# Four-layer network with attention, Hyena convolution and pooling mixers, float32

A Trainium2 kernel in raw Bass, and a series of changes to it. Each change is traced through the code, then its result is given.

The kernel keeps the activations in the eight `XT` cells and runs four layers over them: two with attention, one with attention and a Hyena-style filter done by transform matmuls, and one with windowed pooling. Each float32 operand of the large matmuls is split into a high and a low part, by ScalarE and VectorE, and TensorE sums three products per pair in PSUM. An `Engine` object holds one semaphore per compute engine, and `run` makes every instruction wait for the engine's own previous one as well as for the tokens it is given. A `Cell` carries a `full` token for its readers and a `free` token for its next writer, and a `Landing` counts DMA completions in steps of 16. `new_phase` makes VectorE, ScalarE and GpSimd wait for all compute counts so far before buffers are given to the next phase.

## The inputs

The reference program's inputs, by name, type and shape:

~~~text
x: float32 [1, 512, 1024]
c: float32 [1, 1024]
ctx: float32 [1, 256, 1024]
c_ctx: float32 [1024]
w_mod: float32 [2, 1024, 6144]
b_mod: float32 [2, 6144]
w_in: float32 [2, 1024, 1440]
sink_a: float32 [2, 4]
q_norm_b: float32 [2, 64]
k_norm_b: float32 [2, 64]
mla_q_norm: float32 [2, 256]
mla_kv_norm: float32 [2, 128]
w_uq: float32 [2, 256, 768]
w_uk: float32 [2, 128, 512]
w_uv: float32 [2, 128, 512]
w_out: float32 [2, 1024, 1024]
ln1_g: float32 [2, 1024]
ln1_b: float32 [2, 1024]
w_fc1: float32 [2, 1024, 4096]
w_fc2: float32 [2, 4096, 1024]
ln2_g: float32 [2, 1024]
ln2_b: float32 [2, 1024]
c_2: float32 [1, 1024]
ctx_2: float32 [1, 256, 1024]
c_ctx_2: float32 [1024]
ada_w_2: float32 [2, 1024, 6144]
ada_b_2: float32 [2, 6144]
norm1_g_2: float32 [2, 1024]
norm2_g_2: float32 [2, 1024]
mix_w_in_2: float32 [1, 1024, 3072]
mix_b_in_2: float32 [1, 3072]
mix_w_out_2: float32 [1, 1024, 1024]
mix_b_out_2: float32 [1, 1024]
lam_q1_2: float32 [1, 64]
lam_k1_2: float32 [1, 64]
lam_q2_2: float32 [1, 64]
lam_k2_2: float32 [1, 64]
subln_g_2: float32 [1, 128]
hy_conv_w_2: float32 [1, 3, 1536]
hy_conv_b_2: float32 [1, 1536]
hy_pos_w1_2: float32 [1, 33, 64]
hy_pos_b1_2: float32 [1, 64]
hy_freq1_2: float32 [1, 64]
hy_pos_w2_2: float32 [1, 64, 64]
hy_pos_b2_2: float32 [1, 64]
hy_freq2_2: float32 [1, 64]
hy_pos_w3_2: float32 [1, 64, 1024]
hy_bias_2: float32 [1, 512]
pool_w_2: float32 [1, 4, 256, 256]
pool_scale_2: float32 [1, 1024]
mlp_w1_2: float32 [2, 1024, 4096]
mlp_w2_2: float32 [2, 4096, 1024]
final_g_2: float32 [1024]
~~~

## The kernel

This version passes the check below. Parts that the changes do not touch are left out, as marked.

~~~python
from contextlib import ExitStack
import numpy as np
import concourse.bass as bass
from concourse import mybir
from concourse.alu_op_type import AluOpType as ALU
F32 = mybir.dt.float32
F32R = mybir.dt.float32r
ACT = mybir.ActivationFunctionType
AX = mybir.AxisListType
P = 128
NT = 512
NC = 256
T = NT + NC
NK = 8
EPS = 1e-6
SUB_EPS = 1e-5
ALPHA = 4 ** 0.25
LAM_INIT = 0.2
MAGIC = 12582912.0
PI2 = (6.28125, 0.0019350051879882812, 3.0199159819e-7)
PI = 3.1415925
BOTH = ((0, NT, 0), (NT, NC, 1))
LAT = ((0, NT, 0),)
MARKS = []
# ... lines 25 to 46 left out
VEC, NV = columns()
MATS = ("ident", "R64", "R32", "Rax", "bones", "ones")
class Engine:
    def __init__(self, eng, sem):
        self.eng, self.sem, self.n, self.seen = eng, sem, 0, {}
    def wait(self, *tokens):
        for t in tokens:
            if isinstance(t, list):
                self.wait(*t)
            elif t is not None and self.seen.get(t[0].name, 0) < t[1]:
                self.eng.wait_ge(*t)
                self.seen[t[0].name] = t[1]
    def run(self, f, *tokens):
        self.wait(*tokens)
        if self.n:
            self.wait((self.sem, self.n))
        return self.count(f(self.eng))
    def run_free(self, f, *tokens):
        self.wait(*tokens)
        return self.count(f(self.eng))
    def count(self, ins):
        self.n += 1
        ins.then_inc(self.sem, 1)
        return (self.sem, self.n)
class Landing:
    def __init__(self, sem):
        self.sem, self.n = sem, 0
    def on(self, ins):
        self.n += 16
        ins.then_inc(self.sem, 16)
        return (self.sem, self.n)
class Cell:
    def __init__(self, ap):
        self.ap, self.full, self.free = ap[:], None, None
def program(nc, din, out, plan, dbg=None):
    ctx = ExitStack()
    count = [0]
    def sb(stack, shape, dt=F32):
        count[0] += 1
        return stack.enter_context(nc.sbuf_tensor(f"t{count[0]}", shape, dt))
    def cells(stack, n, shape):
        return [Cell(sb(stack, shape)) for _ in range(n)]
    def sem(name):
        return ctx.enter_context(nc.semaphore(name))
    PE = Engine(nc.tensor, sem("s_pe"))
    V = Engine(nc.vector, sem("s_dve"))
    A = Engine(nc.scalar, sem("s_act"))
    G = Engine(nc.gpsimd, sem("s_pool"))
    SP = Engine(nc.sync, None)
    def tt(o, a, b, op, *w, on=V):
        return on.run(lambda e: e.tensor_tensor(o, a, b, op), *w)
    def ts(o, a, s1, op0, s2, op1, *w, on=V):
        return on.run(lambda e: e.tensor_scalar(o, a, s1, s2, op0, op1), *w)
    def stt(o, a, s, b, op0, op1, *w):
        return V.run(lambda e: e.scalar_tensor_tensor(o, a, s, b, op0, op1), *w)
    def vcopy(o, a, *w):
        return V.run(lambda e: e.tensor_copy(o, a), *w)
    def recip(o, a, *w):
        return V.run(lambda e: e.reciprocal(o, a), *w)
    def reduce(o, a, op, *w, axis=AX.X):
        return V.run(lambda e: e.tensor_reduce(o, a, axis, op), *w)
    def memset(o, x, *w, on=G):
        return on.run(lambda e: e.memset(o, x), *w)
    def actf(f, o, a, *w, bias=0.0, scale=1.0, accum=None):
        if accum is not None:
            return A.run(lambda e: e.activation(o, a, f, bias=bias, scale=scale, accum_out=accum), *w)
        return A.run(lambda e: e.activation(o, a, f, bias=bias, scale=scale), *w)
    def acopy(o, a, *w, scale=1.0):
        return actf(ACT.Copy, o, a, *w, scale=scale)
    def split(hi, lo, src, *w):
        t = acopy(hi, src, *w)
        return [t, tt(lo, src, hi.bitcast(F32), ALU.subtract, t, *w)]
    def mm(o, a, b, start, stop):
        return nc.tensor.matmul(o, a, b, start=start, stop=stop)
    XTt = sb(ctx, [P, NK, T])
    XT = [Cell(XTt[:, k, :]) for k in range(NK)]
    NR, NS = 4, 3
# ... lines 124 to 137 left out
    BK = [ctx.enter_context(nc.psum_tensor(f"bank{i}", [P, 1024], F32)) for i in range(4)]
# ... lines 139 to 141 left out
    def mat(n):
        return mats[:, MATS.index(n), :]
    def v(name, i=0, n=1, rows=P):
        return vec[0:rows, VEC[name] + i:VEC[name] + i + n]
    def new_phase(name=None):
        MARKS.append((name, int(nc.get_next_instruction_name().split("-")[1])))
        for e in (V, A, G):
            e.wait(*[(x.sem, x.n) for x in (PE, V, A, G) if x.n])
    first = Landing(sem("s_vec"))
    rest = Landing(sem("s_rest"))
    outs = Landing(sem("s_outs"))
    vec_in = first.on(nc.scalar.dma_start(vec[:, :], din["vec"]))
    mats_in = Landing(sem("s_mats")).on(nc.scalar.dma_start(mats[:, :, :], din["mats"]))
    for dst, src in ((XTt[:, :, :], din["xT"]), (tabs[:, :, :], din["tabs"][:, 0:4, :]),
                     (sinks[:, :], din["sink_a"]), (band[:, :], din["band"]), (alt_t[:, :], din["alt"])):
        rest_in = rest.on(nc.scalar.dma_start(dst, src))
    for x in XT:
        x.full = rest_in
    tabs_in = rest_in
    def store(dst, src, *w):
        SP.wait(*w)
        return outs.on(nc.sync.dma_start(dst, src))
    def load(name, pairs, *w):
        A.wait(*w)
        land = Landing(sem(name))
        for dst, src in pairs:
            t = land.on(nc.scalar.dma_start(dst, src))
        return t
# ... lines 170 to 187 left out
    def take(key):
        i = len(order)
        order.append(key)
        if plan is None:
            load_tile(i, key)
            split_tile(i)
        else:
            assert plan[i] == key
            while ahead[0] < min(i + NS, len(plan)):
                split_tile(ahead[0])
                ahead[0] += 1
        PE.wait(halves[i])
        return i, whi[:, i % NS, :], wlo[:, i % NS, :]
    def last_use(i, ins):
        taken[i] = PE.count(ins)
        return taken[i]
# ... lines 204 to 208 left out
    for s in range(2):
        src = small[:, 16 * s:16 * s + 16].rearrange("p (v k) -> p v k", v=2)
        halfv = csp[:, s, :, :].rearrange("p k (v h) -> p h v k", h=2)
        csp_in = split(halfv[:, 0], halfv[:, 1], src, silu)
    memset(small[:, 40:41], EPS)
    eps_in = memset(small[:, 41:42], SUB_EPS)
    for l in range(2):
        five = vec[:, VEC[f"q_norm_b{l}"]:VEC[f"q_norm_b{l}"] + 5]
        ts(five, five, 2.0, ALU.mult, 1.0, ALU.mult)
    A.wait(eps_in)
    grow = Cell(growt[:, :])
    mod = [{} for _ in range(4)]
    mod_free = {}
    queue = [(L, g, kk) for L in range(4) for g in range(12) for kk in range(4)]
    queue.reverse()
    pending = []
    def finish_group():
        if not pending:
            return
        L, g = pending.pop()
        PE.wait(mats_in, grow.full, b6.free)
        for j in range(4):
            ins = nc.tensor.transpose(b6.ap[:, 4 * j:4 * j + 4], growt[:, P * j:P * j + P], mat("ident")[0:4, 0:4])
        turned = PE.count(ins)
        grow.free = [turned]
        dst = modt[L % 2][:, 4 * g:4 * g + 4, :]
        src = b6.ap[:, 0:16].rearrange("p (j v h) -> p j v h", v=2, h=2)
        t = reduce(dst, src, ALU.add, turned, mod_free.get(L))
        b6.free = [t]
        bias = v(("b_mod", "ada_b")[L // 2] + str(L % 2), 4 * g, 4)
        one = 1.0 if g in (2, 3, 8, 9) else 0.0
        for s in range(2):
            t = stt(dst[:, :, s], dst[:, :, s], one, bias, ALU.add, ALU.add, t)
        mod[L][g] = t
    def fill(n, upto):
        while n and queue and queue[-1][0] <= upto:
            L, g, kk = queue.pop()
            if kk == 1:
                finish_group()
            i, hi, lo = take(("mod%d" % L, 4 * g + kk))
            PE.wait(csp_in, b7.free)
            for j in range(2):
                for w in (hi, lo):
                    ins = mm(b7.ap[0:4, :], csp[:, L // 2, 2 * kk + j, :], w[:, 512 * j:512 * j + 512],
                             kk == 0 and j == 0 and w is hi, kk == 3 and j == 1 and w is lo)
            t = last_use(i, ins)
            if kk == 3:
                grow.full = acopy(growt[:, :], b7.ap[0:4, :], t, grow.free)
                b7.free = [grow.full]
                pending.append((L, g))
            n -= 1
    def need_mod(L, g):
        while g not in mod[L]:
            if pending and pending[-1] == (L, g):
                finish_group()
            else:
                fill(1, L)
        return mod[L][g]
    def mcol(L, part, k, s):
        return modt[L % 2][:, 8 * part + k, s:s + 1]
    def mod_tok(L, part):
        return [need_mod(L, 2 * part), need_mod(L, 2 * part + 1)]
# ... lines 271 to 287 left out
    def make_h(tmp, Hh, Hl, ranges, gcol, scol, w, source, update=None):
        n = sum(r[1] for r in ranges)
        Hw = []
        for s in range(NK + 2):
            if s < NK:
                b = tmp[s % 3]
                x, made, cell = source(s)
                for o, m, i in ranges:
                    t = ts(b.ap[:, o:o + m], x[:, o:o + m], gcol(s, i), ALU.mult, scol(s, i), ALU.add,
                           made, b.free, w, on=G)
                    h = actf(ACT.Identity, Hh[:, s, o:o + m], x[:, o:o + m], made, w, scale=gcol(s, i), bias=scol(s, i))
                b.full = cell.free = [t, h]
                Hw.append([h])
            if s >= 2:
                k = s - 2
                b = tmp[k % 3]
                t = tt(Hl[:, k, 0:n], b.ap[:, 0:n], Hh[:, k, 0:n].bitcast(F32), ALU.subtract, b.full)
                if update:
                    XT[k].full = update(k, b.full)
                    XT[k].free = None
                b.free = [t]
                Hw[k].append(t)
        return Hw
# ... lines 311 to 316 left out
    def ones_sum(src, w, ranges, start, stop, which="ones"):
        PE.wait(w)
        if start:
            PE.wait(ps[2].free)
        for o, n, _ in ranges:
            ins = mm(ps[2].ap[:, o:o + n], mat(which), src[:, o:o + n], start, stop)
        t = PE.count(ins)
        if stop:
            ps[2].full = t
        return t
    def epsc(e):
        return {EPS: small[:, 40:41], SUB_EPS: small[:, 41:42]}[e]
    def inverse_root(dst, n, scale, eps):
        t = actf(ACT.Sqrt, dst.ap[:, 0:n], ps[2].ap[:, 0:n], ps[2].full, dst.free, scale=scale, bias=epsc(eps))
        ps[2].free = [t]
        dst.full = recip(dst.ap[:, 0:n], dst.ap[:, 0:n], t)
    def sharp_root(dst, n, scale, eps, a, b):
        d, x, y, p = dst.ap[:, 0:n], a[:, 0:n], b[:, 0:n], ps[2].ap[:, 0:n]
        t = actf(ACT.Sqrt, d, p, ps[2].full, dst.free, scale=scale, bias=epsc(eps))
# ... lines 336 to 340 left out
        dst.full = recip(d, y, t)
    def center(mean, sq, rstd, ranges, upto, nfill):
        n = sum(r[1] for r in ranges)
        mean.full = acopy(mean.ap[:, 0:n], ps[2].ap[:, 0:n], ps[2].full, scale=1.0 / 1024)
        ps[2].free = [mean.full]
        for k in range(NK):
            x, q = XT[k], sq[k % 3]
            x.full = tt(x.ap[:, 0:n], x.ap[:, 0:n], mean.ap[:, 0:n], ALU.subtract, mean.full, x.full, x.free)
            q.full = actf(ACT.Square, q.ap[:, 0:n], x.ap[:, 0:n], x.full, q.free)
            x.free = [q.full]
            q.free = [ones_sum(q.ap, q.full, ranges, k == 0, k == NK - 1)]
        fill(nfill, upto)
        inverse_root(rstd, n, 1.0 / 1024, EPS)
    def ln_source(rstd, n, g, b):
        def source(k, _):
            x = XT[k]
# ... lines 357 to 361 left out
    def ln_h(L, n, sh, scl, g, b):
        mt = mod_tok(L, scl) + mod_tok(L, sh)
        for i in range(2 if n > NT else 1):
            m = modt[L % 2][:, 8 * scl:8 * scl + 8, i]
            tt(small[:, 8 * i:8 * i + 8], m, v(g, 0, 8), ALU.mult, mt)
            t = tt(small[:, 16 + 8 * i:24 + 8 * i], m, v(b, 0, 8), ALU.mult)
            tt(small[:, 16 + 8 * i:24 + 8 * i], small[:, 16 + 8 * i:24 + 8 * i], modt[L % 2][:, 8 * sh:8 * sh + 8, i],
               ALU.add, t)
        ts(small[:, 48:56], v(g, 0, 8), ALPHA, ALU.mult, 1.0, ALU.mult)
        return ts(small[:, 56:64], v(b, 0, 8), ALPHA, ALU.mult, 1.0, ALU.mult)
    def ln_make_h(tmp, Hh, Hl, ranges, rstd, w):
        n = sum(r[1] for r in ranges)
        def source(k):
            x = XT[k]
            x.full = tt(x.ap[:, 0:n], x.ap[:, 0:n], rstd.ap[:, 0:n], ALU.mult, rstd.full, x.full, x.free)
            return x.ap, x.full, x
        def update(k, read):
            x = XT[k].ap[:, 0:n]
            return actf(ACT.Identity, x, x, read, w, scale=small[:, 48 + k:49 + k], bias=small[:, 56 + k:57 + k])
        return make_h(tmp, Hh, Hl, ranges, lambda k, i: small[:, 8 * i + k:8 * i + k + 1],
                      lambda k, i: small[:, 16 + 8 * i + k:17 + 8 * i + k], w, source, update)
    def mlp(L, name, ranges, Hh, Hl, Hw, upto, tail):
        n = sum(r[1] for r in ranges)
        with ExitStack() as s:
            Ah, Al = sb(s, [P, NK, n], F32R), sb(s, [P, NK, n], F32R)
            r1, r2 = cells(s, 2, [P, n]), cells(s, 2, [P, n])
            Aw = [None] * NK
            for q in range(4):
                for m in range(NK):
                    acc = dense((name + "fc1", 8 * q + m), Hh, Hl, Hw, ranges)
                    a, b = r1[m % 2], r2[m % 2]
                    a.full = actf(ACT.Relu, a.ap[:, 0:n], acc.ap[:, 0:n], acc.full, a.free)
                    acc.free = [a.full]
                    b.full = tt(b.ap[:, 0:n], a.ap[:, 0:n], a.ap[:, 0:n], ALU.mult, a.full, b.free)
                    a.free = [b.full]
                    Aw[m] = split(Ah[:, m, :], Al[:, m, :], b.ap[:, 0:n], b.full, acc.full)
                    b.free = Aw[m]
                    if m % 4 != 3:
                        fill(1, upto)
                gt = mod_tok(L, 5)
                for m in range(NK):
                    acc = dense((name + "fc2", 8 * q + m), Ah, Al, Aw, ranges)
                    add_gated(acc, m, L, 5, ranges, gt)
                    if q == 3:
                        tail(m)
                    if m % 4 != 3:
                        fill(1, upto)
        new_phase(f"mlp{L}")
    def attend(name, groups, upto, every, Yh, Yl, post=None, lam=None):
        with ExitStack() as s:
            Pb = cells(s, 4, [P, 2, 384])
            E0 = cells(s, 2, [P, 2, 384]) if lam else None
            PT = cells(s, 2, [P, 2, 3, 256])
# ... lines 415 to 421 left out
            def scores(g, c, j, S):
                PE.wait(S.free, g["qw"], g["kw"])
                for r, (k0, n) in enumerate(g["regions"]):
                    ins = mm(S.ap[:, 512 * r:512 * r + n], g["q"](c, j), g["k"](j)[:, k0:k0 + n], True, True)
                S.full = PE.count(ins)
            def soft(g, c, S, p):
                u = state[0] % 6
                state[0] += 1
                row = st[:, u, :]
                Sv = S.ap.rearrange("p (r n) -> p r n", r=2)
                t = S.full
                if g.get("mask"):
                    t = tt(Sv[:, 0, 0:384], Sv[:, 0, 0:384], g["mask"](c), ALU.add, t, rest_in)
                vs, es = view(Sv, g["regions"]), view(p.ap, g["regions"])
                n = len(vs)
                for i, x in enumerate(vs):
                    axis = AX.XY if len(x.shape) == 3 and x.shape[1] > 1 else AX.X
                    one = n == 1 and g.get("sink") is None
                    t = reduce(row[:, 7:8] if one else row[:, i:i + 1], x, ALU.max, t, stat_free.get(u), axis=axis)
                if g.get("sink") is not None:
                    t = ts(row[:, 7:8], row[:, 0:1], row[:, n - 1:n], ALU.max, g["sink"], ALU.max, t, rest_in)
                t = ts(row[:, 7:8], row[:, 7:8], -1.0, ALU.mult, 1.0, ALU.mult, t)
                yield
                sums = []
                for i, (x, y) in enumerate(zip(vs, es)):
                    sums.append(actf(ACT.Exp, y, x, t, p.free, bias=row[:, 7:8], accum=row[:, 3 + i:4 + i]))
                S.free = [sums[-1]]
                p.full = sums[-1]
                if g.get("sink") is not None:
                    sums.append(actf(ACT.Exp, row[:, 3 + n:4 + n], g["sink"], t, bias=row[:, 7:8]))
                yield row, sums, u
            def inverse(row, sums, u):
                total = row[:, 3:4]
                if len(sums) > 1:
                    total = row[:, 6:7]
                    sums = [reduce(total, row[:, 3:3 + len(sums)], ALU.add, sums)]
                return row[:, 7:8], recip(row[:, 7:8], total, sums), u
            def turn_over(g, jc, p, pt):
                T2 = ps[2]
                PE.wait(p.full, T2.free)
# ... lines 462 to 491 left out
            def behind():
                g, gi, jc, p = made.pop(0)
                turn_over(g, jc, p, PT[gi % 2])
                while to_av:
                    av(*to_av.pop(0))
                if jc == len(g["cs"]) - 1:
                    to_av.append((g, PT[gi % 2]))
            def norm():
                g, gi, jc, p, *parts = raised.pop(0)
                if lam is None:
                    r, t, u = inverse(*parts[0])
                    for x in view(p.ap, g["regions"]):
                        p.full = ts(x, x, r, ALU.mult, 1.0, ALU.mult, t, on=G)
                    stat_free[u] = p.full
                else:
                    e0 = parts[2]
                    r0, t0, u0 = inverse(*parts[0])
                    r1, t1, u1 = inverse(*parts[1])
                    scaled = ts(e0.ap, e0.ap, r0, ALU.mult, 1.0, ALU.mult, t0, on=G)
                    t1 = tt(r1, r1, lam[0], ALU.mult, t1, lam[1])
                    p.full = stt(p.ap, p.ap, r1, e0.ap, ALU.mult, ALU.add, t1, scaled)
                    e0.free = [p.full]
                    stat_free[u0] = stat_free[u1] = p.full
                made.append((g, gi, jc, p))
            for ui, (g, gi, jc, c) in enumerate(units):
                p = Pb[ui % 4]
                if lam is None:
                    S = ps[ui % 2]
                    scores(g, c, 0, S)
                    one = soft(g, c, S, p)
                    next(one)
                    if len(made) == 2:
                        behind()
                    now = (g, gi, jc, p, next(one))
                else:
                    e0 = E0[ui % len(E0)]
                    scores(g, c, 0, ps[0])
                    one, two = soft(g, c, ps[0], e0), soft(g, c, ps[1], p)
                    next(one)
                    if len(made) == 2:
                        behind()
                    part0 = next(one)
                    scores(g, c, 1, ps[1])
                    next(two)
                    now = (g, gi, jc, p, part0, next(two), e0)
                if raised:
                    norm()
                raised.append(now)
                if ui % every == every - 1:
                    fill(1, upto)
            norm()
# ... lines 543 to 554 left out
    COS64, SIN64, COS32, SIN32 = (tabs[:, i, :] for i in range(4))
    def debug(name):
        if dbg and name in dbg:
            for k in range(NK):
                t = store(dbg[name][:, k, :], XT[k].ap, XT[k].full)
            for k in range(NK):
                XT[k].free = [t]
    class Jobs:
        def __init__(self):
            self.all = []
# ... lines 565 to 573 left out
    def first_layer(l, Hh, Hl, Hw, H_scope, scope):
# ... lines 575 to 588 left out
        with scope["tmp"] as s:
# ... lines 590 to 601 left out
            def put(dst, rows, r, w, n):
# ... lines 603 to 606 left out
                return got
            def scaled(r, n, g, scale):
                sharp_root(rs, n, scale, EPS, na, sq.ap)
                r.full = stt(r.ap[:, 0:n], r.ap[:, 0:n], g, rs.ap[:, 0:n], ALU.mult, ALU.mult, rs.full, r.full)
                rs.free = [r.full]
                sq.free = [r.full]
            def heads(i, isq, ab, c, g):
                n, rg = (nq, qr) if isq else (T, BOTH)
                acc = dense((name + "in", i), Hh, Hl, Hw, rg)
# ... lines 616 to 697 left out
            for q in range(2):
                i, hi, lo = take((name + "in", 10 + q))
                for b in range(6):
                    dst = ps[b // 2].ap[:, 512 * (b % 2):512 * (b % 2) + 256]
                    for k in range(4):
                        for w, h in ((hi, Hh), (lo, Hh), (hi, Hl)):
                            ins = mm(dst, h[:, 4 * q + k, P * b:P * b + P], w[:, 256 * k:256 * k + 256],
                                     q == 0 and k == 0 and w is hi and h is Hh, q == 1 and k == 3 and h is Hl)
                t = last_use(i, ins)
            vw = []
            for b in range(6):
                src = ps[b // 2].ap[:, 512 * (b % 2):512 * (b % 2) + 256]
                vw.append((vcopy if b % 2 else acopy)(Vab[:, b, :], src, t))
                ps[b // 2].free = vw[-2:]
        new_phase(f"in{l}")
        H_scope.close()
        S3 = ExitStack()
        Yh, Yl = sb(S3, [P, NK, nq], F32R), sb(S3, [P, NK, nq], F32R)
        groups = []
        FULL, CTX = [(0, 384), (384, 384)], [(NT, 256)]
        for ab in (1, 0):
            for h in range(4):
                kv, c = h // 2, h % 2
# ... lines 721 to 735 left out
        for half in range(2):
            i, hi, lo = take((name + "uv", half))
            vw = []
            for b in range(6):
                S = ps[b % 2]
# ... lines 741 to 780 left out
                    qkw.append(tt(qc[64:96, j, 0:NT], t1.ap[32 * j:32 * j + 32, 0:NT], t2.ap[32 * j:32 * j + 32, 0:NT],
                                  ALU.add, t1.full, t2.full))
                    if nq > NT:
                        qkw.append(acopy(qc[64:96, j, NT:nq], r.ap[32 * j:32 * j + 32, NT:nq], r.full))
                for j in range(4):
                    qkw.append((acopy if j % 2 else vcopy)(kc[64:96, j, :], kr[64:96, :], krw))
            new_phase(f"preC{l}")
            groups = []
            for j in range(4):
                h = 4 * half + j
                for part in range(2 if last else 3):
                    groups.append(dict(q=lambda cc, _, j=j: qc[0:96, j, P * cc:P * cc + P],
                                       k=lambda _, j=j: kc[0:96, j, :],
# ... lines 794 to 799 left out
        for m in range(NK):
            acc = dense((name + "out", m), Yh, Yl, [Yw] * NK, qr)
            add_gated(acc, m, L, 2, qr, gt)
            fill(2, L)
            if m:
                ones_sum(XT[m - 1].ap, XT[m - 1].full, qr, m == 1, False)
        XT[7].free = [ones_sum(XT[7].ap, XT[7].full, qr, False, True)]
        for m in range(7):
            XT[m].free = XT[7].free
        new_phase(f"out{l}")
        S3.close()
        scope["stack"].close()
        S3 = ExitStack()
        Hh, Hl = sb(S3, [P, NK, nq], F32R), sb(S3, [P, NK, nq], F32R)
        with ExitStack() as s:
            mean, rstd, *tmp = cells(s, 5, [P, nq])
            w = ln_h(L, nq, 3, 4, f"ln1_g{l}", f"ln1_b{l}")
            center(mean, tmp, rstd, qr, L + 1, 2)
            Hw = ln_make_h(tmp, Hh, Hl, qr, rstd, w)
        new_phase(f"ln1_{l}")
        def tail(m):
            if m:
                ones_sum(XT[m - 1].ap, XT[m - 1].full, qr, m == 1, False)
            if m == 7:
                t = ones_sum(XT[7].ap, XT[7].full, qr, False, True)
                for x in XT:
                    x.free = [t]
        mlp(L, name, qr, Hh, Hl, Hw, L + 1, tail)
        S3.close()
        mod_free[L + 2] = [(V.sem, V.n), (G.sem, G.n)]
    def mixer_memory(nq):
        stack = ExitStack()
        mem = (sb(stack, [P, 2, nq], F32R), sb(stack, [P, 2, nq], F32R), sb(stack, [P, T], F32R),
               sb(stack, [P, T], F32R), sb(stack, [P, T]), sb(stack, [P, 7680]))
        H_scope = ExitStack()
        Hh, Hl = sb(H_scope, [P, NK, T], F32R), sb(H_scope, [P, NK, T], F32R)
        s = ExitStack()
        return dict(stack=stack, mem=mem, tmp=s, cells=cells(s, 5, [P, T])), Hh, Hl, H_scope
    def square_sum(tmp, rstd, ranges):
        n = sum(r[1] for r in ranges)
        for k in range(NK):
# ... lines 841 to 848 left out
    def rms_gain(L, name, part, dst):
        mt = mod_tok(L, part)
        for i in range(2):
            t = tt(dst[:, 8 * i:8 * i + 8], modt[L % 2][:, 8 * part:8 * part + 8, i], v(f"{name}{L - 2}", 0, 8),
                   ALU.mult, mt)
        return t
    def second_h(L, which, ranges, stack, Hh, Hl):
        n = sum(r[1] for r in ranges)
        sh, scl = (0, 1) if which == 1 else (3, 4)
        rstd, *tmp = cells(stack, 4, [P, n])
        ys = cells(stack, 1 if n > NT else 2, [P, n])
        gw = rms_gain(L, f"norm{which}_g", scl, small)
        sw = mod_tok(L, sh)
        square_sum(tmp, rstd, ranges)
        def source(k):
            x, y = XT[k], ys[k % len(ys)]
            return y.ap, tt(y.ap[:, 0:n], x.ap[:, 0:n], rstd.ap[:, 0:n], ALU.mult, x.full, rstd.full, y.free), y
        return make_h(tmp, Hh, Hl, ranges, lambda k, i: small[:, 8 * i + k:8 * i + k + 1],
                      lambda k, i: mcol(L, sh, k, i), [gw] + sw, source)
    def second_mlp(L):
        S = ExitStack()
        Hh, Hl = sb(S, [P, NK, NT], F32R), sb(S, [P, NK, NT], F32R)
        with ExitStack() as s:
            Hw = second_h(L, 2, LAT, s, Hh, Hl)
        new_phase(f"h{L}")
        mlp(L, f"s{L - 2}", LAT, Hh, Hl, Hw, L + 1, lambda m: None)
        S.close()
        debug(f"s{L - 2}")
    def sine(dst, arg, k_, w):
        t = ts(k_, arg, 1.0 / (2 * np.pi), ALU.mult, MAGIC, ALU.add, w)
        t = ts(k_, k_, MAGIC, ALU.subtract, 1.0, ALU.mult, t)
        for c in PI2:
            t = stt(arg, k_, -c, arg, ALU.mult, ALU.add, t)
        t = ts(arg, arg, PI, ALU.min, -PI, ALU.max, t)
        return actf(ACT.Sin, dst, arg, t)
    def hyena_filter(Kc, Ks):
        with ExitStack() as s:
# ... lines 886 to 892 left out
            def layer(lhsT, rhs, b, f, dst, w):
                PE.wait(w, b6.free)
                t = PE.count(mm(b6.ap[0:64, :], lhsT, rhs, True, True))
                t = ts(arg[:, :], b6.ap[0:64, :], v(b, rows=64), ALU.add, v(f, rows=64), ALU.mult, t)
                b6.free = [t]
                return sine(dst, arg[:, :], kk[:, :], t)
            t = layer(w1[:, :], z[:, :], "pb1", "pf1", h1[:, :], lw)
            hw = layer(w2[:, :], h1[:, :], "pb2", "pf2", h2[:, :], t)
            hsh, hsl, hdh, hdl = (sb(s, [P, 4, 512], F32R) for _ in range(4))
            ab = [cells(s, 2, [P, 512]) for _ in range(2)]
            cs2 = cells(s, 2, [P, 512])
            fw = []
            for tc in range(4):
                acc = ps[tc % 2]
                PE.wait(hw, acc.free)
                for j in range(2):
                    ins = mm(acc.ap[:, 512 * j:512 * j + 512], h2[:, P * tc:P * tc + P], w3[:, 512 * j:512 * j + 512],
                             True, True)
                t = PE.count(ins)
                a, b = ab[tc % 2]
                tt(a.ap, acc.ap[:, 0:512], dec[:, tc, :], ALU.mult, t, a.free)
                t = tt(b.ap, acc.ap[:, 512:1024], dec[:, tc, :], ALU.mult)
                acc.free = [t]
                if tc == 0:
                    t = memset(b.ap[0:1, :], 0.0, on=V)
                now = []
                for c, dh, dl, op in ((cs2[0], hsh, hsl, ALU.add), (cs2[1], hdh, hdl, ALU.subtract)):
                    a.free = [tt(c.ap, a.ap, b.ap, op, t, c.free, on=G)]
                    c.free = split(dh[:, tc, :], dl[:, tc, :], c.ap, a.free)
                    now += c.free
                fw.append(now)
            for f in range(4):
                i, hi, lo = take(("dft", f))
                acc = ps[f % 2]
                PE.wait(acc.free)
                for j, (xh, xl) in enumerate(((hsh, hsl), (hdh, hdl))):
                    for k in range(4):
                        PE.wait(fw[k])
                        for w, h in ((hi, xh), (hi, xl), (lo, xh)):
                            ins = mm(acc.ap[:, 512 * j:512 * j + 512], w[:, 512 * j + P * k:512 * j + P * k + P],
                                     h[:, k, :], k == 0 and w is hi and h is xh, k == 3 and w is lo)
                t = last_use(i, ins)
                acc.free = [acopy(Kc[:, f, :], acc.ap[:, 0:512], t), vcopy(Ks[:, f, :], acc.ap[:, 512:1024], t)]
            PE.wait(b6.free, altw)
            for k in range(4):
                for h in (hsh, hsl):
                    ins = mm(b6.ap[0:4, :], alt[:, :], h[:, k, :], k == 0 and h is hsh, k == 3 and h is hsl)
            t = PE.count(ins)
            b6.free = [vcopy(Ks[0:1, 0, :], b6.ap[0:1, :], t)]
        new_phase("filter")
    def hyena(Yh, Yl):
        S = ExitStack()
# ... lines 945 to 952 left out
        with ExitStack() as s:
# ... lines 954 to 957 left out
            for j in range(4):
                for n, ch in enumerate((8 + j, 4 + j, j)):
# ... lines 960 to 963 left out
                    dst = (u[:, j, :], t, x0[:, j, :])[n]
                    ts(dst, b.ap[:, 0:NT], v("cw", ch), ALU.mult, v("cb", ch), ALU.add, b.full)
                    stt(dst, b.ap[:, 1:NT + 1], v("cw", 12 + ch), dst, ALU.mult, ALU.add)
                    w = stt(dst, b.ap[:, 2:NT + 2], v("cw", 24 + ch), dst, ALU.mult, ALU.add)
                    b.free = [w]
                    if n == 1:
                        uw = tt(u[:, j, :], u[:, j, :], t, ALU.mult)
                    fill(1, 2)
        new_phase("hyIn")
        S1.close()
        with ExitStack() as s:
            uh, ul = sb(s, [P, 4, 512], F32R), sb(s, [P, 4, 512], F32R)
            Fh, Fl = sb(s, [P, 8, 512], F32R), sb(s, [P, 8, 512], F32R)
            tmp = [sb(s, [P, 512]) for _ in range(4)]
            utw = []
            for tc in range(4):
                acc = ps[tc % 2]
                PE.wait(acc.free, uw)
                for j in range(4):
                    ins = nc.tensor.transpose(acc.ap[:, P * j:P * j + P], u[:, j, P * tc:P * tc + P], mat("ident"))
                utw.append(split(uh[:, tc, :], ul[:, tc, :], acc.ap[:, 0:512], PE.count(ins)))
                acc.free = utw[-1]
            Fw, by_f = [], []
            for f in range(4):
                i, hi, lo = take(("dft", f))
                acc = ps[f % 2]
                PE.wait(acc.free)
                for j in range(2):
                    for k in range(4):
                        PE.wait(utw[k])
                        for w_, h in ((hi, uh), (hi, ul), (lo, uh)):
                            ins = mm(acc.ap[:, 512 * j:512 * j + 512], w_[:, 512 * j + P * k:512 * j + P * k + P],
                                     h[:, k, :], k == 0 and w_ is hi and h is uh, k == 3 and w_ is lo)
                w = last_use(i, ins)
                Uc, Us = acc.ap[:, 0:512], acc.ap[:, 512:1024]
                a, b, c, d = (x[:, :] for x in tmp)
                tt(a, Uc, Kc[:, f, :], ALU.mult, w, Fw)
                tt(b, Us, Ks[:, f, :], ALU.mult)
                tt(c, Uc, Ks[:, f, :], ALU.mult)
                acc.free = [tt(d, Us, Kc[:, f, :], ALU.mult)]
                if f == 0:
                    vcopy(tmp[2][0:1, :], tmp[1][0:1, :])
                    memset(tmp[1][0:1, :], 0.0, on=V)
                    memset(tmp[3][0:1, :], 0.0, on=V)
                t1 = tt(a, a, b, ALU.subtract)
                t2 = tt(c, c, d, ALU.add)
                Fw = split(Fh[:, f, :], Fl[:, f, :], a, t1) + split(Fh[:, 4 + f, :], Fl[:, 4 + f, :], c, t2)
                by_f.append(Fw)
            banks = (ps[2].ap[:, 0:512], ps[2].ap[:, 512:1024], b6.ap, b7.ap)
            PE.wait(ps[2].free, b6.free, b7.free)
            for n_, q in enumerate((0, 2, 1, 3)):
                i, hi, lo = take(("idft", q))
                PE.wait(by_f[2 * (q % 2)], by_f[2 * (q % 2) + 1])
                for j in range(4):
                    dst = banks[j]
                    for k in range(2):
                        for w_, h in ((hi, Fh), (lo, Fh), (hi, Fl)):
                            ins = mm(dst, h[:, 2 * q + k, P * j:P * j + P], w_[:, 512 * k:512 * k + 512],
                                     n_ == 0 and k == 0 and w_ is hi and h is Fh, n_ == 3 and k == 1 and h is Fl)
                w = last_use(i, ins)
            for j in range(4):
                t = tmp[j][:, :]
                (ps[2], ps[2], b6, b7)[j].free = [stt(t, u[:, j, :], v("hbias", j), banks[j], ALU.mult, ALU.add, w, Fw)]
                w1 = tt(t, t, x0[:, j, :], ALU.mult)
                split(Yh[:, j, :], Yl[:, j, :], t, w1)
        new_phase("fft")
        S.close()
    def mixer_layer():
        nonlocal tabs_in
        L = 2
# ... lines 1034 to 1047 left out
        SY = ExitStack()
# ... lines 1049 to 1155 left out
        SY.close()
        debug("mix")
        second_mlp(2)
    def pool_layer():
        L = 3
        S = ExitStack()
        Dh, Dl = sb(S, [P, NK, NT], F32R), sb(S, [P, NK, NT], F32R)
        with ExitStack() as s:
            gw = rms_gain(L, "norm1_g", 1, small)
            sw = mod_tok(L, 0)
            rstd, *tmp = cells(s, 4, [P, NT])
            square_sum(tmp, rstd, LAT)
            rc = sb(s, [P, 4, NT])
            rc_in = load("s_rc", [(rc[:, :, :], din["rcount"])])
            W = NT + 32
            work = {e: (cells(s, 2, [P, W]), sb(s, [P, W]), sb(s, [P, W]), cells(s, 2, [P, NT])) for e in (V, G)}
            for a, b, c, _ in work.values():
                for x in (a[0].ap, a[1].ap, b[:, :], c[:, :]):
                    zeroed = memset(x, 0.0)
            for e in (V, A, G):
                e.wait(zeroed, rc_in, gw, sw)
            turns = {V: 0, G: 0}
            Dw, mids = [None] * NK, {}
            def prepare(k, e):
                x, a = XT[k], work[e][0][turns[e] % 2]
                mid = a.ap[:, 16:16 + NT]
                t = tt(mid, x.ap[:, 0:NT], rstd.ap, ALU.mult, x.full, rstd.full, a.free)
                x.free = [t]
                a.full = actf(ACT.Identity, mid, mid, t, scale=small[:, k:k + 1], bias=mcol(L, 0, k, 0))
                mids[k] = (a, work[e][3][turns[e] % 2])
                turns[e] += 1
            def windows(k, e):
                a, o = mids[k]
                g, src, w = k // 2, a.ap, a.full
                for i in range(g + 1):
                    dst = work[e][1 + i % 2]
                    w = tt(dst[:, 0:W - 16], src[:, 0:W - 16], src[:, 1 << i:W - 16 + (1 << i)], ALU.add, w, on=e)
                    src = dst
                at = 16 - (1 << g)
                w = tt(o.ap, src[:, at:at + NT], rc[:, g, :], ALU.mult, w, o.free, on=e)
                o.full = tt(o.ap, o.ap, a.ap[:, 16:16 + NT], ALU.subtract, w, on=e)
                a.free = [o.full]
            def halve(k):
                o = mids[k][1]
                Dw[k] = o.free = split(Dh[:, k, :], Dl[:, k, :], o.ap, o.full)
            on_v, on_g = (0, 1, 2, 4, 6), (3, 5, 7)
            prepare(3, G)
            prepare(0, V)
            for i, k in enumerate(on_v):
                if i in (2, 3):
                    halve(on_g[i - 2])
                if i < 3:
                    windows(on_g[i], G)
                if i < 2:
                    prepare(on_g[i + 1], G)
                if i < 4:
                    prepare(on_v[i + 1], V)
                windows(k, V)
                halve(k)
            halve(7)
            gt = mod_tok(L, 2)
            gp = tt(small[:, 24:32], modt[1][:, 16:24, 0], v("pool_scale", 0, 8), ALU.mult, gt)
            for q in range(2):
                i, hi, lo = take(("pool", q))
                for m in range(4):
                    acc = ps[m % 2]
                    PE.wait(acc.free)
                    for k in range(2):
                        src_k = 2 * (2 * q + m // 2) + k
                        PE.wait(Dw[src_k])
                        ws = slice(256 * m + P * k, 256 * m + P * k + P)
                        for n, (w, h) in enumerate(((hi, Dh), (hi, Dl), (lo, Dh))):
                            ins = mm(acc.ap[:, 0:NT], w[:, ws], h[:, src_k, :], k == 0 and n == 0, k == 1 and n == 2)
                    t = last_use(i, ins) if m == 3 else PE.count(ins)
                    x = XT[4 * q + m]
                    x.full = stt(x.ap[:, 0:NT], acc.ap[:, 0:NT], small[:, 24 + 4 * q + m:25 + 4 * q + m], x.ap[:, 0:NT],
                                 ALU.mult, ALU.add, t, gp, x.full, x.free)
                    acc.free = [x.full]
        new_phase("pool")
        S.close()
        debug("pool")
        second_mlp(3)
    need_mod(0, 3)
    V.wait(rest_in)
    scope, Hh, Hl, H_scope = mixer_memory(T)
    mt = mod_tok(0, 0) + mod_tok(0, 1)
    Hw = make_h(scope["cells"], Hh, Hl, BOTH, lambda k, i: mcol(0, 1, k, i), lambda k, i: mcol(0, 0, k, i),
                mt, lambda k: (XT[k].ap, XT[k].full, XT[k]), lambda k, w: acopy(XT[k].ap, XT[k].ap, w, scale=ALPHA))
    new_phase("start")
    first_layer(0, Hh, Hl, Hw, H_scope, scope)
    scope, Hh, Hl, H_scope = mixer_memory(NT)
    rstd, mean, *tmp = scope["cells"]
    w = ln_h(1, T, 0, 1, "ln2_g0", "ln2_b0")
    center(mean, tmp, rstd, BOTH, 1, 2)
# ... lines 1250 to 1262 left out
    with ExitStack() as s:
        rstd, *tmp = cells(s, 4, [P, NT])
        square_sum(tmp, rstd, LAT)
        for k in range(NK):
            x = XT[k]
            t = stt(x.ap[:, 0:NT], x.ap[:, 0:NT], v("final_g", k), rstd.ap, ALU.mult, ALU.mult, rstd.full, x.full, x.free)
            store(out[:, k, :], x.ap[:, 0:NT], t)
    SP.wait((outs.sem, outs.n))
    ctx.close()
    return order
# ... lines 1273 to 1279 left out
def stack(tiles):
    return np.ascontiguousarray(np.stack(tiles))
# ... lines 1282 to 1294 left out
def constants():
# ... lines 1296 to 1309 left out
    def freqs(n):
        return (np.float32(10000.0) ** (-np.arange(n, dtype=np.float32) / np.float32(n))).astype(np.float32)
# ... lines 1312 to 1315 left out
    a64 = np.tile(half_table(16), (4, 1))
    a32 = np.tile(half_table(8), (8, 1))
    f = freqs(16)
    ar, ac = row.astype(np.float32)[None] * f[:, None], col.astype(np.float32)[None] * f[:, None]
    aax = np.tile(np.concatenate([ar, ar, ac, ac], 0), (2, 1))
# ... lines 1321 to 1337 left out
    C, S = np.cos(a), np.sin(a)
# ... lines 1339 to 1344 left out
def layout(i):
# ... lines 1346 to 1356 left out
    for l in range(2):
# ... lines 1358 to 1363 left out
        put(f"q_norm_b{l}", np.tile(a["q_norm_b"][l], 2))
        put(f"k_norm_b{l}", np.tile(a["k_norm_b"][l], 2))
# ... lines 1366 to 1385 left out
    def feature_major(x):
        return np.ascontiguousarray(x.T.reshape(NK, P, -1).transpose(1, 0, 2))
# ... lines 1388 to 1399 left out
    for l in range(2):
# ... lines 1401 to 1405 left out
        cols += [1024 + r(P), 1152 + r(P), 1280 + r(P), np.tile(1408 + r(32), 4)]
# ... lines 1407 to 1431 left out
def built(nc, plan, debug=()):
    din = {n: nc.dram_tensor(f"in_{n}", s, F32, kind="ExternalInput").ap() for n, s in shapes().items()}
    out = nc.dram_tensor("out_x", (P, NK, NT), F32, kind="ExternalOutput").ap()
    dbg = {n: nc.dram_tensor(f"dbg_{n}", (P, NK, T), F32, kind="ExternalOutput").ap() for n in debug}
# ... lines 1436 to 1447 left out
~~~

## The check

Each version is built for the chip and then run in the instruction-level simulator with its race detector on. The run must end, and the outputs must be finite and agree with the reference within bounds. A version can fail by a data race (a PSUM bank conflict among them), a semaphore race, a deadlock, NaN or inf, wrong values, a read of memory that it has not written, or a refusal by the build. The simulator fills memory that was never written with NaN and refuses most reads of bytes that still belong to an earlier tile.

## Change 1, to the kernel above

~~~diff
--- before.py
+++ after.py
@@ -1202,8 +1202,6 @@
             prepare(3, G)
             prepare(0, V)
             for i, k in enumerate(on_v):
-                if i in (2, 3):
-                    halve(on_g[i - 2])
                 if i < 3:
                     windows(on_g[i], G)
                 if i < 2:
@@ -1212,7 +1210,8 @@
                     prepare(on_v[i + 1], V)
                 windows(k, V)
                 halve(k)
-            halve(7)
+                if 2 <= i:
+                    halve(on_g[i - 2])
             gt = mod_tok(L, 2)
             gp = tt(small[:, 24:32], modt[1][:, 16:24, 0], v("pool_scale", 0, 8), ALU.mult, gt)
             for q in range(2):
~~~

The change moves the `halve` calls for the pool layer's G-side tiles from the top of the loop and from after it to the end of rounds 2, 3 and 4. Two things are to be checked: whether each G-side `o` cell still holds its own tile when `halve` reads it, and whether every `Dw[k]` is set before `PE.wait(Dw[src_k])` uses it.

`prepare` picks the `o` cell with `work[e][3][turns[e] % 2]`. On G it runs for tiles 3, 5 and 7 with `turns[G]` at 0, 1 and 2, so tiles 3 and 7 share cell 0 and tile 5 has cell 1. Round 0 fills cell 0 through `windows(3, G)`. In round 2 `windows(on_g[i], G)` is `windows(7, G)`, whose write waits on `o.free`, and only `halve` sets that. `halve(3)` now stands at the end of the same round, so `o.free` is still None and tile 7 overwrites tile 3. `halve(3)` then waits on `o.full`, by now tile 7's token, and splits tile 7 into `Dh[:, 3, :]` and `Dl[:, 3, :]`. Every step is ordered, so no race appears.

`halve(k)` sets `Dw` 0, 1, 2, 4 and 6, and rounds 2, 3 and 4 set 3, 5 and 7, all before the `q` loop. The waits are therefore complete, but with `q` 0 and `m` 2 or 3 `src_k` reaches 3, and `XT[2]` and `XT[3]` are updated from tile 7 in place of tile 3.

Verdict: it gives wrong values.

Result: the version gave wrong values.

~~~text
output 0 (1, 512, 1024): relative error 3.868e-01 (under 2e-2 is asked for); farthest at (0, 83, 457): 4.386228084564209 for -2.3919248580932617
~~~

## Change 2, to the kernel above

~~~diff
--- before.py
+++ after.py
@@ -1160,6 +1160,7 @@
         L = 3
         S = ExitStack()
         Dh, Dl = sb(S, [P, NK, NT], F32R), sb(S, [P, NK, NT], F32R)
+        Dw = []
         with ExitStack() as s:
             gw = rms_gain(L, "norm1_g", 1, small)
             sw = mod_tok(L, 0)
@@ -1168,51 +1169,28 @@
             rc = sb(s, [P, 4, NT])
             rc_in = load("s_rc", [(rc[:, :, :], din["rcount"])])
             W = NT + 32
-            work = {e: (cells(s, 2, [P, W]), sb(s, [P, W]), sb(s, [P, W]), cells(s, 2, [P, NT])) for e in (V, G)}
-            for a, b, c, _ in work.values():
-                for x in (a[0].ap, a[1].ap, b[:, :], c[:, :]):
-                    zeroed = memset(x, 0.0)
-            for e in (V, A, G):
-                e.wait(zeroed, rc_in, gw, sw)
-            turns = {V: 0, G: 0}
-            Dw, mids = [None] * NK, {}
-            def prepare(k, e):
-                x, a = XT[k], work[e][0][turns[e] % 2]
-                mid = a.ap[:, 16:16 + NT]
-                t = tt(mid, x.ap[:, 0:NT], rstd.ap, ALU.mult, x.full, rstd.full, a.free)
-                x.free = [t]
-                a.full = actf(ACT.Identity, mid, mid, t, scale=small[:, k:k + 1], bias=mcol(L, 0, k, 0))
-                mids[k] = (a, work[e][3][turns[e] % 2])
-                turns[e] += 1
-            def windows(k, e):
-                a, o = mids[k]
-                g, src, w = k // 2, a.ap, a.full
+            a, b, c = (sb(s, [P, W]) for _ in range(3))
+            d = cells(s, 2, [P, NT])
+            for x in (a, b, c):
+                zeroed = memset(x[:, :], 0.0)
+            V.wait(zeroed, rc_in, gw, sw)
+            for k in range(NK):
+                x = XT[k]
+                mid = a[:, 16:16 + NT]
+                x.free = [tt(mid, x.ap[:, 0:NT], rstd.ap, ALU.mult, x.full, rstd.full)]
+                ts(mid, mid, small[:, k:k + 1], ALU.mult, mcol(L, 0, k, 0), ALU.add)
+                g = k // 2
+                src = a
                 for i in range(g + 1):
-                    dst = work[e][1 + i % 2]
-                    w = tt(dst[:, 0:W - 16], src[:, 0:W - 16], src[:, 1 << i:W - 16 + (1 << i)], ALU.add, w, on=e)
+                    dst = (b, c)[i % 2]
+                    tt(dst[:, 0:W - 16], src[:, 0:W - 16], src[:, 1 << i:W - 16 + (1 << i)], ALU.add)
                     src = dst
                 at = 16 - (1 << g)
-                w = tt(o.ap, src[:, at:at + NT], rc[:, g, :], ALU.mult, w, o.free, on=e)
-                o.full = tt(o.ap, o.ap, a.ap[:, 16:16 + NT], ALU.subtract, w, on=e)
-                a.free = [o.full]
-            def halve(k):
-                o = mids[k][1]
-                Dw[k] = o.free = split(Dh[:, k, :], Dl[:, k, :], o.ap, o.full)
-            on_v, on_g = (0, 1, 2, 4, 6), (3, 5, 7)
-            prepare(3, G)
-            prepare(0, V)
-            for i, k in enumerate(on_v):
-                if i in (2, 3):
-                    halve(on_g[i - 2])
-                if i < 3:
-                    windows(on_g[i], G)
-                if i < 2:
-                    prepare(on_g[i + 1], G)
-                if i < 4:
-                    prepare(on_v[i + 1], V)
-                windows(k, V)
-                halve(k)
-            halve(7)
+                o = d[k % 2]
+                tt(o.ap, src[:, at:at + NT], rc[:, g, :], ALU.mult, o.free)
+                t = tt(o.ap, o.ap, mid, ALU.subtract)
+                Dw.append(split(Dh[:, k, :], Dl[:, k, :], o.ap, t))
+                o.free = Dw[-1]
             gt = mod_tok(L, 2)
             gp = tt(small[:, 24:32], modt[1][:, 16:24, 0], v("pool_scale", 0, 8), ALU.mult, gt)
             for q in range(2):
@@ -1236,7 +1214,6 @@
         debug("pool")
         second_mlp(3)
     need_mod(0, 3)
-    V.wait(rest_in)
     scope, Hh, Hl, H_scope = mixer_memory(T)
     mt = mod_tok(0, 0) + mod_tok(0, 1)
     Hw = make_h(scope["cells"], Hh, Hl, BOTH, lambda k, i: mcol(0, 1, k, i), lambda k, i: mcol(0, 0, k, i),
~~~

The change replaces the pool layer's two-engine window scheme with one loop on V over buffers `a`, `b`, `c` and two `d` cells, and drops `V.wait(rest_in)` before the first layer. Two things are to be checked: whether every V read of data loaded under `s_rest` is still ordered after `rest_in`, and whether each `d` cell is rewritten only after its previous `split` has read it.

Five DMAs add 16 each to `s_rest`, so `rest_in` stands for 80, the full sum, reached only when all five have landed. In the first `make_h`, `made` is `XT[k].full`, which is `rest_in`, and both the G `ts` and the A `actf` wait for it. V's subtract there reads only the temporary and `Hh`, behind `b.full`. V's work in `finish_group` reads `b6`, `modt` and `vec`. `new_phase("start")` then makes V wait for the counts of A and G, which puts the later V reads of `XT` and `tabs` after the landing. The mask and sink reads in `soft` pass `rest_in` themselves.

The multiply into `d[k % 2]` carries `o.free`, the pair from the split of tile k - 2: A's copy and V's subtract, which are both readers. `a`, `b` and `c` are touched by V alone after `V.wait(zeroed, rc_in, gw, sw)`, and `run` waits for V's previous count. `Dw` grows in order 0 to 7, so `Dw[src_k]` names the right split.

Verdict: it passes the check.

Result: the version passed the check.

## Change 3, on top of change 2

~~~diff
--- before.py
+++ after.py
@@ -151,8 +151,7 @@
     rest = Landing(sem("s_rest"))
     outs = Landing(sem("s_outs"))
     vec_in = first.on(nc.scalar.dma_start(vec[:, :], din["vec"]))
-    mats_in = Landing(sem("s_mats")).on(nc.scalar.dma_start(mats[:, :, :], din["mats"]))
-    for dst, src in ((XTt[:, :, :], din["xT"]), (tabs[:, :, :], din["tabs"][:, 0:4, :]),
+    for dst, src in ((mats[:, :, :], din["mats"]), (XTt[:, :, :], din["xT"]), (tabs[:, :, :], din["tabs"][:, 0:4, :]),
                      (sinks[:, :], din["sink_a"]), (band[:, :], din["band"]), (alt_t[:, :], din["alt"])):
         rest_in = rest.on(nc.scalar.dma_start(dst, src))
     for x in XT:
@@ -216,6 +215,7 @@
         five = vec[:, VEC[f"q_norm_b{l}"]:VEC[f"q_norm_b{l}"] + 5]
         ts(five, five, 2.0, ALU.mult, 1.0, ALU.mult)
     A.wait(eps_in)
+    V.wait(rest_in)
     grow = Cell(growt[:, :])
     mod = [{} for _ in range(4)]
     mod_free = {}
@@ -226,7 +226,7 @@
         if not pending:
             return
         L, g = pending.pop()
-        PE.wait(mats_in, grow.full, b6.free)
+        PE.wait(rest_in, grow.full, b6.free)
         for j in range(4):
             ins = nc.tensor.transpose(b6.ap[:, 4 * j:4 * j + 4], growt[:, P * j:P * j + P], mat("ident")[0:4, 0:4])
         turned = PE.count(ins)
@@ -441,7 +441,6 @@
                 if g.get("sink") is not None:
                     t = ts(row[:, 7:8], row[:, 0:1], row[:, n - 1:n], ALU.max, g["sink"], ALU.max, t, rest_in)
                 t = ts(row[:, 7:8], row[:, 7:8], -1.0, ALU.mult, 1.0, ALU.mult, t)
-                yield
                 sums = []
                 for i, (x, y) in enumerate(zip(vs, es)):
                     sums.append(actf(ACT.Exp, y, x, t, p.free, bias=row[:, 7:8], accum=row[:, 3 + i:4 + i]))
@@ -449,7 +448,7 @@
                 p.full = sums[-1]
                 if g.get("sink") is not None:
                     sums.append(actf(ACT.Exp, row[:, 3 + n:4 + n], g["sink"], t, bias=row[:, 7:8]))
-                yield row, sums, u
+                return row, sums, u
             def inverse(row, sums, u):
                 total = row[:, 3:4]
                 if len(sums) > 1:
@@ -518,22 +517,17 @@
                 if lam is None:
                     S = ps[ui % 2]
                     scores(g, c, 0, S)
-                    one = soft(g, c, S, p)
-                    next(one)
                     if len(made) == 2:
                         behind()
-                    now = (g, gi, jc, p, next(one))
+                    now = (g, gi, jc, p, soft(g, c, S, p))
                 else:
                     e0 = E0[ui % len(E0)]
                     scores(g, c, 0, ps[0])
-                    one, two = soft(g, c, ps[0], e0), soft(g, c, ps[1], p)
-                    next(one)
                     if len(made) == 2:
                         behind()
-                    part0 = next(one)
+                    part0 = soft(g, c, ps[0], e0)
                     scores(g, c, 1, ps[1])
-                    next(two)
-                    now = (g, gi, jc, p, part0, next(two), e0)
+                    now = (g, gi, jc, p, part0, soft(g, c, ps[1], p), e0)
                 if raised:
                     norm()
                 raised.append(now)
@@ -981,16 +975,15 @@
                 PE.wait(acc.free, uw)
                 for j in range(4):
                     ins = nc.tensor.transpose(acc.ap[:, P * j:P * j + P], u[:, j, P * tc:P * tc + P], mat("ident"))
-                utw.append(split(uh[:, tc, :], ul[:, tc, :], acc.ap[:, 0:512], PE.count(ins)))
-                acc.free = utw[-1]
-            Fw, by_f = [], []
+                utw += split(uh[:, tc, :], ul[:, tc, :], acc.ap[:, 0:512], PE.count(ins))
+                acc.free = utw[-2:]
+            Fw = []
             for f in range(4):
                 i, hi, lo = take(("dft", f))
                 acc = ps[f % 2]
-                PE.wait(acc.free)
+                PE.wait(acc.free, utw)
                 for j in range(2):
                     for k in range(4):
-                        PE.wait(utw[k])
                         for w_, h in ((hi, uh), (hi, ul), (lo, uh)):
                             ins = mm(acc.ap[:, 512 * j:512 * j + 512], w_[:, 512 * j + P * k:512 * j + P * k + P],
                                      h[:, k, :], k == 0 and w_ is hi and h is uh, k == 3 and w_ is lo)
@@ -1008,22 +1001,21 @@
                 t1 = tt(a, a, b, ALU.subtract)
                 t2 = tt(c, c, d, ALU.add)
                 Fw = split(Fh[:, f, :], Fl[:, f, :], a, t1) + split(Fh[:, 4 + f, :], Fl[:, 4 + f, :], c, t2)
-                by_f.append(Fw)
-            banks = (ps[2].ap[:, 0:512], ps[2].ap[:, 512:1024], b6.ap, b7.ap)
-            PE.wait(ps[2].free, b6.free, b7.free)
-            for n_, q in enumerate((0, 2, 1, 3)):
+            PE.wait(ps[0].free, ps[1].free, Fw)
+            for q in range(4):
                 i, hi, lo = take(("idft", q))
-                PE.wait(by_f[2 * (q % 2)], by_f[2 * (q % 2) + 1])
                 for j in range(4):
-                    dst = banks[j]
+                    dst = ps[j // 2].ap[:, 512 * (j % 2):512 * (j % 2) + 512]
                     for k in range(2):
                         for w_, h in ((hi, Fh), (lo, Fh), (hi, Fl)):
                             ins = mm(dst, h[:, 2 * q + k, P * j:P * j + P], w_[:, 512 * k:512 * k + 512],
-                                     n_ == 0 and k == 0 and w_ is hi and h is Fh, n_ == 3 and k == 1 and h is Fl)
+                                     q == 0 and k == 0 and w_ is hi and h is Fh, q == 3 and k == 1 and h is Fl)
                 w = last_use(i, ins)
             for j in range(4):
+                acc = ps[j // 2]
+                src = acc.ap[:, 512 * (j % 2):512 * (j % 2) + 512]
                 t = tmp[j][:, :]
-                (ps[2], ps[2], b6, b7)[j].free = [stt(t, u[:, j, :], v("hbias", j), banks[j], ALU.mult, ALU.add, w, Fw)]
+                acc.free = [stt(t, u[:, j, :], v("hbias", j), src, ALU.mult, ALU.add, w, Fw)]
                 w1 = tt(t, t, x0[:, j, :], ALU.mult)
                 split(Yh[:, j, :], Yl[:, j, :], t, w1)
         new_phase("fft")
~~~

The change loads `mats` under `s_rest`, makes `soft` a plain function called after `behind()`, and moves the inverse transform's sums to `ps[0]` and `ps[1]` with merged waits. Two things are to be checked: whether the last `Fw` covers every write to `Fh` and `Fl` that the matmuls read, and whether `soft` still takes its own unit's `S.full` and `p.free` after `behind()`.

For each `f`, A writes slices `f` and `4 + f` of `Fh` and V the same slices of `Fl`, and `Fw` holds two A and two V tokens. `run` makes each engine wait for its previous count, so the counts of `f` 3 are reached only after all eight slices of both are written. `PE.wait(ps[0].free, ps[1].free, Fw)` also covers V's last reads of `Uc` and `Us` for `f` 2 and 3. The matmuls and `src` name the same halves of `ps[j // 2]`, 512 words or one bank each. `mats` makes six loads, so `rest_in` is 96, and `finish_group` waits for it.

`scores` sets `S.full` just before `behind()`, and `soft` reads it at its call. In the version it starts from, the `Exp` reads of `S` also came after `behind()`, with `S.free` renewed only there, so `S` already had to stay untouched. With two in `made` and one in `raised`, `behind()` takes unit `ui - 3`, whose `Pb[(ui - 3) % 4]` is another cell than `p`. `p.free` was read after `behind()` before too.

Verdict: it passes the check.

Result: the version passed the check.
